# A change to a kernel

A Trainium2 kernel in Tile. Each change is traced through the code before it is run; then its result is given, and at the end why.

## The inputs

From the reference program:

~~~python
D_MODEL = 1024
BATCH = 1
SEQ = 512
DEPTH = 2
HEAD_DIM = 64
N_A_LAYERS = DEPTH // 2
N_B_LAYERS = DEPTH - N_A_LAYERS
MEM_LEN = 256
MEM_HEADS = 4
MEM_W = MEM_HEADS * HEAD_DIM
RWKV_HEADS = (D_MODEL - MEM_W) // HEAD_DIM
RWKV_W = RWKV_HEADS * HEAD_DIM
DECAY_LORA = 64
AAA_LORA = 64
GATE_LORA = 128
RWKV_SHIFT_W = 3 * RWKV_W + DECAY_LORA + AAA_LORA + GATE_LORA
A_IN_W = RWKV_SHIFT_W + MEM_W
DIL_GROUPS = ((128, 1), (512, 4), (2048, 16))
DIL_GROUP_HEADS = 4
DIL_HEADS = len(DIL_GROUPS) * DIL_GROUP_HEADS
DIL_W = DIL_HEADS * HEAD_DIM
DIL_OUT_W = DIL_GROUP_HEADS * HEAD_DIM
BLOCK = 128
NUM_BUCKETS = 32
MAX_DISTANCE = 2048
D_FF = 2816
NORM_EPS = 1e-6
LNX_EPS = 64e-5
NEG_INF = -1e30
kernel_name = 'yoco_rwkv7_dilated_macaron_hybrid'
~~~

The reference program's inputs, by name, type and shape:

~~~text
x: float32 [1, 512, 1024]
mem: float32 [1, 256, 1024]
ffn_pre_norm: float32 [2, 1024]
ffn_pre_w_in: float32 [2, 1024, 5632]
ffn_pre_w_out: float32 [2, 2816, 1024]
mix_norm: float32 [2, 1024]
ffn_post_norm: float32 [2, 1024]
ffn_post_w_in: float32 [2, 1024, 5632]
ffn_post_w_out: float32 [2, 2816, 1024]
mem_norm: float32 [2, 1024]
mem_w_kv: float32 [2, 1024, 512]
mem_q_norm: float32 [2, 64]
mem_k_norm: float32 [2, 64]
a_w_in: float32 [1, 1024, 2816]
a_shift_mu: float32 [1, 2560]
a_w0: float32 [1, 768]
a_w_up: float32 [1, 64, 768]
a_a0: float32 [1, 768]
a_a_up: float32 [1, 64, 768]
a_g_up: float32 [1, 128, 768]
a_kk_scale: float32 [1, 768]
a_k_a: float32 [1, 768]
a_r_k: float32 [1, 12, 64]
a_lnx_g: float32 [1, 768]
a_lnx_b: float32 [1, 768]
a_w_out: float32 [1, 1024, 1024]
b_w_q: float32 [1, 1024, 1024]
b_q_norm: float32 [1, 64]
b_w_out: float32 [1, 512, 1024]
kv_norm: float32 [1024]
kv_w: float32 [1024, 1536]
kv_k_norm: float32 [64]
rel_bias: float32 [32, 12]
~~~

## The kernel

This version passes the check below. Parts that the changes do not touch are left out, as marked.

~~~python
import math
from contextlib import ExitStack, contextmanager
import numpy as np
import concourse.bass as bass
import concourse.tile as tile
from concourse import mybir
from concourse._compat import with_exitstack
F32 = mybir.dt.float32
F32R = mybir.dt.float32r
AF = mybir.ActivationFunctionType
ALU = mybir.AluOpType
AX = mybir.AxisListType
PSUM = bass.MemoryType.PSUM
P = 128
T = 512
TH = T // 2
D = 1024
KD = D // P
FF = 2816
NF = FF // P
HD = 64
NPAIR = 6
MEM = 256
C = 64
WB = 4
# ... lines 26 to 29 left out
NEG = -1e30
# ... lines 31 to 43 left out
    same = (i[:, None] // HD == i[None, :] // HD).astype(f)
    ident = np.eye(P, dtype=f)
# ... lines 46 to 52 left out
    hot, neg = np.zeros((32, 9, 256), f), np.full((12, 9, 256), NEG, f)
# ... lines 54 to 63 left out
        hot[t5_buckets(dist)[ok], v, m[ok]] = 1.0
# ... lines 65 to 84 left out
    order = np.concatenate([np.arange(2304, 2560)] + [
        np.concatenate([768 + j * P + np.arange(P), j * P + np.arange(P), 1536 + sw[j * P:(j + 1) * P]])
        for j in range(NPAIR)] + [np.arange(2560, 2816)])
# ... lines 88 to 101 left out
    vec = []
    def col(v):
        vec.append(np.asarray(v).reshape(-1, P))
        return sum(x.shape[0] for x in vec) - vec[-1].shape[0]
    at = {}
# ... lines 107 to 131 left out
    def __init__(self, net, gain, square=True, n=T, pool=None, tags=("uh", "ul"), sums="vector", place=None, later=False,
                 turns=False):
        self.net, self.gain, self.square, self.n, self.place = net, gain, square, n, place
        self.pool, self.tags, self.turns = pool or net.xp, tags, turns
        self.parts, self.acc = {}, None
        self.sums, self.later, self.left = getattr(net.nc, sums), later, []
    def add(self, x, j=None):
        net, nc, n = self.net, self.net.nc, self.n
# ... lines 140 to 152 left out
        self.parts[j] = h, l
# ... lines 154 to 157 left out
    def squares(self):
        net, nc = self.net, self.net.nc
        for x in self.left:
            sq = net.xp.tile([P, T], F32, tag="sq", bufs=3, name=net.nm("sq"))[:, :self.n]
            nc.scalar.activation(sq, x, AF.Square)
            if self.acc is not None:
                self.sums.tensor_tensor(sq, sq, self.acc, op=ALU.add)
            self.acc = sq
        self.left = []
    def rstd(self, bank):
        return self.spread(self.column(bank()), bank())
    def column(self, ps):
        net, nc, n = self.net, self.net.nc, self.n
        ps = ps[:, :n // P]
        for b in range(n // P):
            nc.tensor.matmul(ps[:, b:b + 1], self.acc[:, b * P:(b + 1) * P], net.ones[:, :1], start=True, stop=True,
                             skip_group_check=True)
        c = net.xp.tile([P, T // P], F32, tag="rcol", bufs=2, name=net.nm("rcol"))[:, :n // P]
        nc.scalar.activation(c, ps, AF.Sqrt, bias=net.eps, scale=1.0 / D)
        nc.vector.reciprocal(c, c)
        return c
    def spread(self, c, ps):
        net, nc, n = self.net, self.net.nc, self.n
        for b in range(n // P):
            nc.tensor.matmul(ps[:, b * P:(b + 1) * P], c[:, b:b + 1].broadcast_to([P, P]), net.ident, start=True,
                             stop=True, skip_group_check=True)
        r = net.xp.tile([P, T], F32, tag="rstd", bufs=2, name=net.nm("rstd"))[:, :n]
        nc.scalar.activation(r, ps[:, :n], AF.Copy)
        return r
WAIT, FREE = "wait", "free"
class Meter:
    def __init__(self):
        self.clock = dict(tensor=0.0, vector=0.0, scalar=0.0, gpsimd=0.0)
        self.written, self.read = {}, {}
        self.end = 0.0
        self.banks = set()
        self.ways, self.small = 1, False
# ... lines 195 to 234 left out
    def __init__(self, meter, name, real):
        self._meter, self._name, self._real = meter, name, real
# ... lines 237 to 245 left out
    def __init__(self, nc):
        self.meter = Meter()
        self.sync = nc.sync
        for n in self.meter.clock:
            setattr(self, n, Engine(self.meter, n, getattr(nc, n)))
def weave(meter, strands):
    live = [[0.0, None, s] for s in strands]
# ... lines 253 to 255 left out
        now = meter.clock["tensor"]
# ... lines 257 to 275 left out
def run(gen):
    for _ in gen:
        pass
class Net:
    def __init__(self, tc, ctx, ap, at):
        self.tc, self.nc, self.ap, self.at = tc, Core(tc.nc), ap, at
        self.meter = self.nc.meter
        self.cp = ctx.enter_context(tc.tile_pool(name="const", bufs=1))
        self.wp = ctx.enter_context(tc.tile_pool(name="weights", bufs=2))
        self.xp = ctx.enter_context(tc.tile_pool(name="state", bufs=1))
        self.n = 0
        self.split = 0
        self.slots = {}
    def nm(self, s):
        self.n += 1
        return f"{s}_{self.n}"
    def take(self, pool, shape, dtype, tag, bufs):
        t = pool.tile(shape, dtype, tag=tag, bufs=bufs, name=self.nm(tag))
        if pool.space == PSUM:
            self.meter.banks.add(t.tensor.name)
        self.meter.follow(self.slots.setdefault((id(pool), tag), []), bufs, t)
        return t
    def load_vectors(self):
        nc = self.nc
        self.vec = self.cp.tile(list(self.ap["vec"].shape), F32, name="vec")
# ... lines 301 to 317 left out
    def v(self, name, j=0):
        c = self.at[name] + j
        return self.vec[:, c:c + 1]
    def weight(self, src):
        nc = self.nc
        nb = src.shape[1]
        raw = self.take(self.wp, [P, WB, P], F32, "raw", 6)[:, :nb]
# ... lines 325 to 329 left out
        eng = nc.vector if self.busy_gpsimd or self.split % 2 and not self.busy_vector else nc.gpsimd
        eng.tensor_tensor(lo, raw, hi.bitcast(F32), op=ALU.subtract)
        return hi, lo
    busy_vector = busy_gpsimd = False
    ready = ()
    def plus(self, out, a, b, op=ALU.add):
        self.turn = (self.turn + 1) % 3
        (self.nc.vector if self.turn else self.nc.gpsimd).tensor_tensor(out, a, b, op=op)
    turn = 0
    def raw(self, src):
        t = self.take(self.wp, [P, WB, P], F32, "raw", 6)
        self.nc.sync.dma_start(t, src)
        return t
    def both(self, raw, eng=None):
        nb = raw.shape[1]
        hi = self.take(self.wp, [P, WB, P], F32R, "whi", 4)[:, :nb]
        lo = self.take(self.wp, [P, WB, P], F32R, "wlo", 4)[:, :nb]
# ... lines 347 to 355 stand in the diff
            for a, b in ((hi, xh), (hi, xl), (lo, xh)):
                self.nc.tensor.matmul(ps, a[:, k], b, start=first, stop=False, skip_group_check=True)
                first = False
    def dense(self, jobs, mov, side=1):
        nk = jobs[0][1].shape[1]
        for c in range(0, nk, WB):
            for g in range(0, len(jobs), side):
                two = [(ps, *self.weight(src[:, c:min(c + WB, nk)])) for ps, src in jobs[g:g + side]]
                for k in range(c, min(c + WB, nk)):
                    xh, xl = mov[k]
                    first, last = k == 0, k == nk - 1
# ... lines 367 to 371 left out
    def split_into(self, hi, lo, src, gain=None):
# ... lines 373 to 379 left out
    def add_state(self, old, j, ps, nexts, dst, scale=None, permute=False, x=None):
# ... lines 381 to 385 left out
        else:
            view = (lambda t: t.rearrange("p (i r) -> p r i", r=DIL)) if permute else (lambda t: t)
            out = x.rearrange("p (r i) -> p r i", r=DIL) if permute else x
            nc.vector.scalar_tensor_tensor(out, view(ps), 0.5, view(scale), op0=ALU.mult, op1=ALU.mult)
            nc.vector.tensor_tensor(out, out, view(old), op=ALU.add)
        for op in nexts:
            op.add(x, j)
        nc.sync.dma_start(dst[:, j], x)
    def turns(self, xin, gain, place, room):
        nc = self.nc
        vec, act = nc.vector, nc.scalar
        pool, tags, slots = place
# ... lines 398 to 441 stand in the diff
                    h = self.take(tp, [P, T], F32R, tags[m % 2], slots)
# ... lines 443 to 625 stand in the diff
        nc.scalar.activation(sq, t, AF.Square)
        yield WAIT
        ps = bank("sc")[:, :n]
        nc.tensor.matmul(ps, self.same, sq, start=True, stop=True)
        nc.scalar.activation(sq, ps, AF.Sqrt, bias=self.eps, scale=1.0 / HD)
        yield WAIT
# ... lines 632 to 638 left out
    def memory_attention(self, j, q, kv, pool, bank, out):
        nc = self.nc
        kh, vt = kv
# ... lines 642 to 682 left out
    def mixer_a(self, xin, u, kv, mid, nexts, dst, after):
        nc, tc = self.nc, self.tc
        w = self.ap["wa_in"]
        with ExitStack() as ctx:
            pool = ctx.enter_context(tc.tile_pool(name="mixa", bufs=1, reuse_waits="tile"))
            pp = ctx.enter_context(tc.tile_pool(name="psa", bufs=2, space=PSUM, reuse_waits="tile"))
            def bank(tag, shape=(P, T)):
                return self.take(pp, list(shape), F32, tag, BANKS[tag])
# ... lines 691 to 749 left out
            def memory(j):
                yield from until(lambda: len(q) > j)
                yield from self.head_norm(om[j], q[j], self.v("mq0"), self.tmp, bank, T)
                yield from until(lambda: self.made[NPAIR - 1])
                yield from self.memory_attention(j, om[j], kv, pool, bank, om[j])
# ... lines 755 to 764 left out
            def finish():
                for j in range(NPAIR):
                    yield from until(lambda: self.made[j])
                    y = self.big("y", 8)
                    yield from self.rwkv_finish(j, y)
                    ys.append(y)
# ... lines 771 to 786 left out
    def big(self, tag, bufs=1, shape=(P, T), dtype=F32):
        return self.take(self.pool, list(shape), dtype, tag, bufs)
    def tmp(self):
        return self.big("tmp", self.tmps)
    def turned(self, src):
        ps = self.bank("sc", (P, 4, P))
# ... lines 793 to 795 left out
    def rwkv_prepare(self, j):
        nc = self.nc
        vec, gp, act, pe = nc.vector, nc.gpsimd, nc.scalar, nc.tensor
# ... lines 799 to 814 left out
        vec.tensor_tensor_scan(L, self.reset, lw, 0.0, op0=ALU.mult, op1=ALU.add)
        yield WAIT
        E = self.big("E", 2, (P, NCH, C + 1))
# ... lines 818 to 823 left out
        pe.matmul(ss, self.same, sq, start=True, stop=True)
# ... lines 825 to 832 left out
        AR = self.big("AR", 2, (P, 4, 2, P))
# ... lines 834 to 836 left out
        vec.scalar_tensor_tensor(b2, ta, 1.0, kk, op0=ALU.add, op1=ALU.mult)
# ... lines 838 to 846 left out
        vec.tensor_tensor(k2, k, ta, op=ALU.mult)
        yield WAIT
        kappa = self.big("kappa")
        gp.tensor_tensor(kappa, k2, Ei, op=ALU.mult)
# ... lines 851 to 853 left out
        ps = self.turned(lambda b: v[:, b * P:(b + 1) * P])
        vt = self.big("vt", 2, (P, 4, P))
# ... lines 856 to 860 left out
        vec.tensor_tensor(bv, bon, v, op=ALU.mult)
# ... lines 862 to 865 left out
        vec, gp, act, pe = nc.vector, nc.gpsimd, nc.scalar, nc.tensor
        d = self.made[j]
        AR, beta, kappa, vt = d["AR"], d["beta"], d["kappa"], d["vt"]
# ... lines 869 to 888 left out
        gp.tensor_tensor(TT, Ab, wide(self.first), op=ALU.mult)
        gp.tensor_tensor(TT, TT, wide(self.stack), op=ALU.add)
# ... lines 891 to 920 left out
        ps = self.turned(lambda b: AR[:, b, 0])
        act.activation(SA[:, :, :, :C].rearrange("p e b u -> p b e u"), ps.rearrange("p b (e u) -> p b e u", e=2),
                       AF.Copy)
        ps = self.bank("sc", (P, 8, C))
# ... lines 925 to 932 left out
        ps = [self.bank("sc", (P, 4, P)) for _ in range(2)]
# ... lines 934 to 948 left out
        vec, gp, act, pe = nc.vector, nc.gpsimd, nc.scalar, nc.tensor
        d = self.made[j]
        E, AR, vt, bv = d["E"], d["AR"], d["vt"], d["bv"]
# ... lines 952 to 971 left out
        py = [self.bank("py", (P, 2, 4, C)) for _ in range(2)]
# ... lines 973 to 1011 left out
        pe.matmul(mean, self.same, y0, start=True, stop=True)
# ... lines 1013 to 1017 left out
        pe.matmul(var, self.same, sq, start=True, stop=True)
# ... lines 1019 to 1027 left out
        vec.tensor_tensor(y, g, y0, op=ALU.mult)
        yield WAIT
    def project_out(self, xin, parts, first, wname, bank, nexts, dst, tags=("mm",), ahead=1, room=()):
        w, olds = self.ap[wname], []
        for j in range(0, KD, 2):
# ... lines 1033 to 1037 left out
            for i in range(2):
                self.add_state(olds[j + i], j + i, ps[i], nexts, dst, x=room[j + i] if room else None)
    def reload(self, operand, src):
        for j in range(KD):
            x = self.xp.tile([P, T], F32, tag="xin", bufs=2, name=self.nm("xin"))
            self.nc.sync.dma_start(x, src[:, j])
            operand.add(x)
            yield FREE
    def bias_rows(self, rows, dst, pool, tmp, bank):
        nc = self.nc
# ... lines 1048 to 1069 stand in the diff
        with ExitStack() as ctx:
            pool = ctx.enter_context(tc.tile_pool(name="mixb", bufs=1, reuse_waits="tile"))
            pp = ctx.enter_context(tc.tile_pool(name="psb", bufs=2, space=PSUM, reuse_waits="tile"))
            def bank(tag, shape=(P, T)):
                return self.take(pp, list(shape), F32, tag, BANKS[tag])
            self.bank, self.pool, self.tmps, self.probs = bank, pool, 7, ("mpr", 2)
            bias = pool.tile([P, 4, 9, P], F32, name="bias")
            base = bdram[0:1, 0:1, 0:1]
            for j in range(4):
                nc.sync.dma_start(bias[:, j], bass.AP(tensor=base.tensor, offset=base.offset + j * 9 * 256 + 127,
# ... lines 1080 to 1083 left out
            kh = pool.tile([P, 6, T], F32, name="kh")
            vt = pool.tile([P, 4, 768], F32, name="vt")
# ... lines 1086 to 1184 left out
            def memory():
                for j in range(2):
                    yield from until(lambda: ("q", 6 + j) in done)
                    qs = self.tmp()
                    yield from self.head_norm(qs, q[6 + j], self.v("mq1"), self.tmp, bank, T)
                    yield from self.memory_attention(j, qs, kv, pool, bank, om[2 + j])
                    remembered.append(j)
            def operands(ks):
                out = []
                for k in ks:
                    out.append(tuple(ukv.pool.tile([P, T], F32R, tag=t, bufs=KD, name=self.nm(t)) for t in ukv.tags))
# ... lines 1196 to 1202 left out
            run(self.project_out(mid, operands([0, 1]), 2, "wb_out", bank, nexts, dst, ("py", "mm", "sc", "sc"), 3, q))
            self.busy_vector = False
            after()
def trunk(tc, at, ap, out):
    nc = tc.nc
    with ExitStack() as ctx:
        net = Net(tc, ctx, ap, at)
        dram = ctx.enter_context(tc.tile_pool(name="scratch", bufs=1, space=bass.MemoryType.DRAM))
        xd = [dram.tile([P, KD, T], F32, name=f"xd{i}") for i in range(7)]
        rdram = dram.tile([12, 9 * 256], F32, name="rdram")
# ... lines 1213 to 1234 stand in the diff
            kv += [p.tile([P, 2, MEM], F32, name=net.nm("memkv")) for _ in range(2)]
            with tc.tile_pool(name="first", bufs=1, reuse_waits="tile") as pool:
                for j in (0, 2, 4, 6, 1, 3, 5, 7):
                    x = pool.tile([P, T], F32, name=net.nm("x"))
                    nc.sync.dma_start(x, ap["xT"][:, j])
# ... lines 1240 to 1257 stand in the diff
                rkv = net.ffn(xd[2], "10", op, [nxt], xd[3], place=(pool, ("kvh", "kvl"), KD))
                op, nxt = nxt, Operand(net, "g11", sums="gpsimd", later=True, turns=True)
                net.mixer_b(xd[3], op, rkv, ukv, xd[2], kv, bdram, xd[6], [nxt], xd[4], lambda: lead("11", nxt))
        net.ffn(xd[4], "11", nxt, [], out)
def kernel(**inputs):
    import concourse.bacc as bacc
    from concourse.bass_utils import run_bass_kernel_spmd
    arrays, at = pack(**{k: np.asarray(v) for k, v in inputs.items()})
    nc = bacc.Bacc("TRN2", target_bir_lowering=False, num_devices=1, dynamic_dma_scratch_size=1024)
    ap = {n: nc.dram_tensor(n, a.shape, mybir.dt.from_np(a.dtype), kind="ExternalInput").ap()
# ... lines 1268 to 1274 left out
~~~

## The check

Each version is built for the chip and then run in the instruction-level simulator with its race detector on. The run must end, and the outputs must be finite and agree with the reference within bounds. A version can fail by a data race, a semaphore race, a deadlock, NaN or inf, wrong values, a read of memory that it has not written, or a refusal by the build. The simulator fills memory that was never written with NaN and refuses most reads of bytes that still belong to an earlier tile. Tile gives a tile its slot at its first write; tiles of one tag take their slots in the order in which the code first writes them, while other ready work may be reordered; a deadlock over slots is found when the kernel is built.

## Change 1, to the kernel above

~~~diff
--- before.py
+++ after.py
@@ -347,9 +347,11 @@
         self.nc.scalar.activation(hi, raw, AF.Copy)
         (eng or self.nc.vector).tensor_tensor(lo, raw, hi.bitcast(F32), op=ALU.subtract)
         return hi, lo
+    def begins(self, which):
+        w1 = self.ap[f"w1_{which}"]
+        return [w1[m + i * NF][:, :WB] for m in range(2) for i in range(2)]
     def lead(self, which):
-        w1 = self.ap[f"w1_{which}"]
-        return [self.both(self.raw(w1[m + i * NF][:, :WB])) for m in range(2) for i in range(2)]
+        return [self.both(self.raw(w)) for w in self.begins(which)]
     def product(self, ps, w, movs, first):
         hi, lo = w
         for k, (xh, xl) in enumerate(movs):
@@ -398,44 +400,58 @@
         t2, t3, t4 = [], [], []
         def pair():
             return [self.take(pool, [P, 2, TH], F32R, t, slots) for t in tags]
-        def split(h, l, src):
-            act.activation(h, src, AF.Copy)
-            self.plus(l, src, h.bitcast(F32), ALU.subtract)
-            return h, l
-        for i in range(KD // 2):
-            a, b = (room(i, q).rearrange("p (s u) -> p s u", s=2) for q in range(2))
-            for q, x in enumerate((a, b)):
-                nc.sync.dma_start(x, xin[:, 2 * i + q].rearrange("p (s u) -> p s u", s=2))
+        def step(i, a, b):
             g = self.v(gain, 2 * i + 1)
             act.activation(a, a, AF.Copy, scale=self.v(gain, 2 * i))
+            yield
             vec.scalar_tensor_tensor(b[:, 1], b[:, 1], g, a[:, 1], op0=ALU.mult, op1=ALU.subtract)
             vec.tensor_tensor(a[:, 0], b[:, 1], a[:, 0], op=ALU.add)
             vec.scalar_tensor_tensor(b[:, 0], b[:, 0], g, a[:, 0], op0=ALU.mult, op1=ALU.subtract)
-            h, l = split(*pair(), b)
+            yield
+            h, l = pair()
             t4.append((h[:, 0], l[:, 0]))
             t3.append((h[:, 1], l[:, 1]))
             if i % 2 == 0:
-                two = pair()
-            t2.append(split(two[0][:, i % 2], two[1][:, i % 2], a[:, 0]))
-        return t2, t3, t4
-    def ffn(self, xin, which, u, nexts, dst, permute=False, second=None, place=None):
+                both.extend(pair())
+            h2, l2 = (t[:, i % 2] for t in both[-2:])
+            t2.append((h2, l2))
+            act.activation(h, b, AF.Copy)
+            act.activation(h2, a[:, 0], AF.Copy)
+            yield
+            vec.tensor_tensor(l, b, h.bitcast(F32), op=ALU.subtract)
+            vec.tensor_tensor(l2, a[:, 0], h2.bitcast(F32), op=ALU.subtract)
+        both = []
+        rooms = [[room(i, q).rearrange("p (s u) -> p s u", s=2) for q in range(2)] for i in range(KD // 2)]
+        for i, r in enumerate(rooms):
+            for q, x in enumerate(r):
+                nc.sync.dma_start(x, xin[:, 2 * i + q].rearrange("p (s u) -> p s u", s=2))
+        return t2, t3, t4, [step(i, *rooms[i]) for i in range(KD // 2)]
+    def ffn(self, xin, which, u, nexts, dst, permute=False, second=None, place=None, follow=None):
         nc, tc = self.nc, self.tc
-        vec, act, gp = nc.vector, nc.scalar, nc.gpsimd
+        vec, act, gp, pe = nc.vector, nc.scalar, nc.gpsimd, nc.tensor
         w1, w2 = self.ap[f"w1_{which}"], self.ap[f"w2_{which}"]
         sub = ALU.subtract
         with ExitStack() as ctx:
             hp = ctx.enter_context(tc.tile_pool(name=self.nm("ffn"), bufs=1, reuse_waits="tile"))
             pp = ctx.enter_context(tc.tile_pool(name=self.nm("ffnps"), bufs=1, space=PSUM, reuse_waits="tile"))
-            ctx.enter_context(tc.manual_schedule(engines={mybir.EngineType.PE}))
+            ctx.enter_context(tc.manual_schedule())
             tp, tags, slots = place or (hp, ("th", "tl"), 7)
             def bank():
-                return self.take(pp, [P, 2, TH], F32, "fps", 6)
+                return self.take(pp, [P, T], F32, "fps", 6)
             def extra(tag=None):
                 return self.take(pp, [P, T], F32, "ex", 2)
+            def two(t):
+                return t.rearrange("p (s u) -> p s u", s=2)
             def tile_g():
-                return self.take(hp, [P, 2, TH], F32, "g", 7)
-            def split_hidden():
+                return self.take(hp, [P, 2, TH], F32, "g", 6)
+            def tmp():
+                return self.take(hp, [P, MEM], F32, "mt", 6)
+            raw_h = [self.take(hp, [P, 2, T], F32, "h", NF // 2 + 1) for _ in range(NF // 2)]
+            hh = []
+            def split_hidden(eng):
                 m = len(hh)
+                if m == NF:
+                    return
                 if m < NF - 2 * slots:
                     h = self.take(hp, [P, T], F32R, "hh", NF - 2 * slots)
                 else:
@@ -443,183 +459,278 @@
                 if m % 2 == 0:
                     self.low = self.take(hp, [P, 2, T], F32R, "h", NF // 2 + 1)
                 x = raw_h[m // 2][:, m % 2]
+                low = self.low[:, m % 2]
                 act.activation(h, x, AF.Copy)
-                gp.tensor_tensor(self.low[:, m % 2], x, h.bitcast(F32), op=sub)
-                hh.append((h, self.low[:, m % 2]))
-            def tmp():
-                return self.take(hp, [P, MEM], F32, "mt", 6)
-            raw_h = [self.take(hp, [P, 2, T], F32, "h", NF // 2 + 1) for _ in range(NF // 2)]
-            hh = []
-            S = hp.tile([P, 11, WB, P], F32, name=self.nm("S"))
+                soon(1, lambda: eng.tensor_tensor(low, x, h.bitcast(F32), op=sub))
+                hh.append((h, low))
             b11, t1 = ([tuple(t[:, s] for t in u.parts[k]) for k in range(0, KD, 2)] for s in (slice(0, TH), slice(TH, T)))
             b21, b22 = ([tuple(t[:, s] for t in u.parts[k]) for k in range(1, KD, 2)] for s in (slice(0, TH), slice(TH, T)))
-            class Quarters:
+            halves = {0: [u.parts[k] for k in range(0, KD, 2)], 1: [u.parts[k] for k in range(1, KD, 2)]}
+            form = {1: ("11", b11), 2: ("12", b21), 3: ("S4", b22), 5: ("S1", t1)}
+            rs = []
+            def quarter(m, n):
+                src = w1[m + NF * (n[0] == "2")]
+                return src[:, WB:] if n[1] == "2" else src[:, :WB]
+            class Job:
+                def __init__(j, src, movs, ps, first=False, then=None):
+                    j.src, j.movs, j.ps, j.first, j.then = src, movs, ps, first, then
+                    j.t = j.m = None
+                def load(j):
+                    if not callable(j.src):
+                        nb = j.src.shape[1]
+                        j.t = self.take(self.wp, [P, WB, P], F32, "raw", 6)[:, :nb]
+                        nc.sync.dma_start(j.t, j.src)
+                def both(j):
+                    j.w = self.both(j.src() if callable(j.src) else j.t)
+                def run(j):
+                    movs = j.movs() if callable(j.movs) else j.movs
+                    self.product(j.ps(), j.w, movs, j.first)
+            def lazily(make):
+                have = []
+                def get():
+                    if not have:
+                        have.append(make())
+                    return have[0]
+                return get
+            class Pair:
+                def __init__(q, p):
+                    q.p = p
+                    q.S = {}
+                    q.X, q.Y, q.Z = (lazily(lambda: two(bank())) for _ in range(3))
+                def need(q, i, n):
+                    t = self.take(hp, [P, WB, P], F32, "sraw", 6)
+                    nc.sync.dma_start(t, quarter(2 * q.p + i, n))
+                    q.S[i, n] = t
+                def sum(q, i, n):
+                    a, b, op = {"S1": ("21", "22", ALU.add), "S2": ("S1", "11", sub), "S3": ("11", "21", sub),
+                                "S4": ("12", "S2", sub)}[n]
+                    t = self.take(hp, [P, WB, P], F32, "S", 6)
+                    gp.tensor_tensor(t, q.S[i, a], q.S[i, b], op=op)
+                    q.S[i, n] = t
+                def jobs(q, n):
+                    name, _ = form.get(n, ({4: "22", 6: "S2", 7: "S3"}.get(n), None))
+                    get = {1: q.X, 2: q.X, 6: q.Y, 7: q.Y, 4: q.Y, 5: q.Z, 3: q.Z}[n]
+                    def one(i):
+                        src = (lambda: q.S[i, name]) if name[0] == "S" else quarter(2 * q.p + i, name)
+                        return Job(src, lambda: form[n][1], lambda: get()[:, i], n in (1, 5, 6) and i == 0,
+                                   (lambda: q.then(n)) if i else None)
+                    two = [one(0), one(1)]
+                    for i, j in enumerate(two):
+                        j.m = 2 * q.p + i
+                    return two
+                def then(q, n):
+                    h = raw_h[q.p]
+                    if n == 1:
+                        q.s1 = tile_g()
+                        act.activation(q.s1, q.X(), AF.Copy)
+                    elif n == 6:
+                        q.s2 = tile_g()
+                        vec.tensor_tensor(q.s2, q.Y(), q.s1, op=ALU.add)
+                    elif n == 7:
+                        q.s3 = tile_g()
+                        vec.tensor_tensor(q.s3, q.Y(), q.s1, op=ALU.add)
+                        vec.tensor_tensor(q.s3, q.Z(), q.s3, op=ALU.add)
+                    elif n == 2:
+                        q.g = tile_g()
+                        vec.tensor_tensor(q.g, q.X(), rs[0], op=ALU.mult)
+                        soon(1, lambda: act.activation(q.g, q.g, AF.Silu))
+                    elif n == 4:
+                        vec.tensor_tensor(q.s1, q.Y(), q.s1, op=ALU.add)
+                        vec.tensor_tensor(h[:, :, :TH], q.s1, q.g, op=ALU.mult)
+                    elif n == 3:
+                        g = q.s2
+                        vec.tensor_tensor(g, q.Z(), g, op=ALU.add)
+                        vec.tensor_tensor(g, g, rs[1], op=ALU.mult)
+                        soon(1, lambda: act.activation(g, g, AF.Silu))
+                        soon(2, lambda: vec.tensor_tensor(h[:, :, TH:], q.s3, g, op=ALU.mult))
+            class Whole:
                 def __init__(q, m):
-                    q.m, q.have = m, {}
-                def raw(q, n):
-                    if n not in q.have:
-                        src = w1[q.m + NF * (n[0] == "2")]
-                        src = src[:, WB:] if n[1] == "2" else src[:, :WB]
-                        if n == "22":
-                            q.have[n] = S[:, 8 + self.fourth % 3]
-                            self.fourth += 1
-                            nc.sync.dma_start(q.have[n], src)
-                        else:
-                            q.have[n] = self.raw(src)
-                    return q.have[n]
-                def sums(q):
-                    at = [S[:, (self.eighth + i) % 8] for i in range(3)]
-                    self.eighth += 3
-                    s1, s2, s3 = at
-                    gp.tensor_tensor(s1, q.raw("21"), q.raw("22"), op=ALU.add)
-                    gp.tensor_tensor(s2, s1, q.raw("11"), op=sub)
-                    gp.tensor_tensor(s3, q.raw("11"), q.raw("21"), op=sub)
-                    q.have.update(S1=s1, S2=s2, S3=s3)
-                def last(q):
-                    s4 = S[:, self.eighth % 8]
-                    self.eighth += 1
-                    gp.tensor_tensor(s4, q.raw("12"), q.have["S2"], op=sub)
-                    q.have["S4"] = s4
-            self.fourth = self.eighth = 0
-            form = {1: ("11", b11), 2: ("12", b21), 3: ("S4", b22), 5: ("S1", t1)}
-            quarters, banks, tiles = {}, {}, {}
-            rs = []
-            def step(n, p):
-                if p not in quarters:
-                    quarters[p] = [Quarters(2 * p + i) for i in range(2)]
-                    banks[p] = [bank() for _ in range(3)]
-                    tiles[p] = {}
-                X, Y, Z = banks[p]
-                d = tiles[p]
-                ps = {1: X, 2: X, 6: Y, 7: Y, 4: Y, 5: Z, 3: Z}[n]
-                name, movs = form[n]
-                for q in quarters[p]:
-                    if n == 5:
-                        q.sums()
-                    if n == 2:
-                        q.last()
-                for i, q in enumerate(quarters[p]):
-                    w = self.both(q.have[name] if name[0] == "S" else q.raw(name), gp if n == 4 else vec)
-                    self.product(ps[:, i], w, movs, n in (1, 5, 6) and i == 0)
-                if n == 1:
-                    d["s1"] = tile_g()
-                    act.activation(d["s1"], X, AF.Copy)
-                elif n == 6:
-                    d["s2"] = tile_g()
-                    vec.tensor_tensor(d["s2"], Y, d["s1"], op=ALU.add)
-                elif n == 7:
-                    d["s3"] = tile_g()
-                    vec.tensor_tensor(d["s3"], Y, d["s1"], op=ALU.add)
-                    vec.tensor_tensor(d["s3"], Z, d["s3"], op=ALU.add)
-                elif n == 2:
-                    g = d["g"] = tile_g()
-                    vec.tensor_tensor(g, X, rs[0], op=ALU.mult)
-                    act.activation(g, g, AF.Silu)
-                elif n == 4:
-                    vec.tensor_tensor(d["s1"], Y, d["s1"], op=ALU.add)
-                    vec.tensor_tensor(raw_h[p][:, :, :TH], d["s1"], d["g"], op=ALU.mult)
-                elif n == 3:
-                    g = d["s2"]
-                    vec.tensor_tensor(g, Z, g, op=ALU.add)
-                    vec.tensor_tensor(g, g, rs[1], op=ALU.mult)
-                    act.activation(g, g, AF.Silu)
-                    vec.tensor_tensor(raw_h[p][:, :, TH:], d["s3"], g, op=ALU.mult)
-            whole = [bank().rearrange("p s u -> p (s u)") for _ in range(4)]
-            early = [tile_g() for _ in range(2)]
-            mine = [w1[m + i * NF] for m in range(2) for i in range(2)]
-            begun = self.ready or self.lead(which)
+                    q.m = m
+                    q.ps = [lazily(bank) for _ in range(2)]
+                    q.early = lazily(tile_g)
+                def job(q, i, odd):
+                    src = quarter(q.m, f"{i + 1}{odd + 1}")
+                    job = Job(src, halves[odd], q.ps[i], not odd, lambda: (q.finish if odd else q.copy)(i))
+                    job.m = q.m
+                    return job
+                def jobs(q):
+                    return [q.job(i, odd) for odd in range(2) for i in range(2)]
+                def copy(q, i):
+                    act.activation(q.early()[:, i], q.ps[i]()[:, :TH], AF.Copy)
+                def finish(q, i):
+                    ps, e, h = q.ps[i](), q.early()[:, i], raw_h[q.m // 2][:, q.m % 2]
+                    vec.tensor_tensor(e, ps[:, TH:], e, op=ALU.add)
+                    if not rs:
+                        waiting.append(lambda: q.gated(i, ps, e, h))
+                    else:
+                        q.gated(i, ps, e, h)
+                def gated(q, i, ps, e, h):
+                    if i == 0:
+                        vec.tensor_tensor(h[:, :TH], ps[:, :TH], r[:, :TH], op=ALU.mult)
+                        vec.tensor_tensor(h[:, TH:], e, r[:, TH:], op=ALU.mult)
+                        soon(1, lambda: act.activation(h, h, AF.Silu))
+                    else:
+                        def last():
+                            vec.tensor_tensor(h[:, :TH], ps[:, :TH], h[:, :TH], op=ALU.mult)
+                            vec.tensor_tensor(h[:, TH:], e, h[:, TH:], op=ALU.mult)
+                        soon(1, last)
+            waiting, now = [], [0]
+            def soon(n, f):
+                mark(now[0] + n, f)
+            first = [Whole(m) for m in range(2)]
+            seven = [p for p in range(1, NF // 2) if p % 2 == 1 and p < NF // 2 - 1]
+            others = [j for p in range(1, NF // 2) if p not in seven for m in (2 * p, 2 * p + 1) for j in Whole(m).jobs()]
+            evens = [q.job(i, 0) for q in first for i in range(2)]
+            jobs = evens + [q.job(i, 1) for q in first for i in range(2)]
+            marks = {}
+            def mark(at, f):
+                marks.setdefault(at, []).append(f)
+            order = (1, 5, 2, 6, 7, 4, 3)
+            starts = {}
+            for p in seven:
+                q = Pair(p)
+                for n in order:
+                    starts[p, n] = len(jobs)
+                    jobs += q.jobs(n)
+                    if others:
+                        jobs.append(others.pop(0))
+                at = starts[p, 1]
+                for i in range(2):
+                    for n, d in (("21", -6), ("22", -6), ("11", -4), ("12", 5)):
+                        mark(at + d + i, lambda q=q, i=i, n=n: q.need(i, n))
+                    for n, d in (("S1", -2 + i), ("S2", 1 + 2 * i), ("S3", 2 + 2 * i), ("S4", 8 + 2 * i)):
+                        mark(at + d, lambda q=q, i=i, n=n: q.sum(i, n))
+            last_turn = starts[seven[-1], 3]
+            jobs += others
+            n1 = len(jobs)
+            there = {m: max(c for c, j in enumerate(jobs) if j.m == m) + 3 for m in range(NF)}
+            at = 0
+            for m in range(NF):
+                early = m < NF - 2 * slots
+                at = max(at + (10 if early else m % 2), there[m], 0 if early else last_turn)
+                mark(at, lambda e=gp if early or m % 2 else vec: split_hidden(e))
+            before, products, after = second(tmp, extra) if second else ((), [], ())
+            outs = []
+            for j in range(KD):
+                if j == 2:
+                    jobs += [Job(*x) for x in products]
+                    behind = len(jobs) + 1
+                get = lazily(bank)
+                def old(j=j):
+                    t = self.xp.tile([P, T], F32, tag="xin", bufs=2, name=self.nm("xin"))
+                    nc.sync.dma_start(t, xin[:, j])
+                    outs.append(t)
+                def then(j=j, get=get):
+                    self.add_state(outs[j], j, get(), nexts, dst, r, permute)
+                mark(len(jobs) - 4, old)
+                for c in range(0, NF, WB):
+                    src = w2[j][:, c:min(c + WB, NF)]
+                    jobs.append(Job(src, lambda c=c: hh[c:c + WB], get, c == 0, then if c + WB >= NF else None))
+            tail = [Job(w, None, None) for w in self.begins(follow)] if follow else []
+            before, after = iter(before), iter(after)
+            ahead, loads = 3, 8
+            ready = self.ready or self.lead(which)
             self.ready = ()
-            odd = [self.raw(w[:, WB:]) for w in mine]
-            for k in range(0, KD, 2):
-                for ps, w in zip(whole, begun):
-                    self.product(ps, [t[:, k // 2:k // 2 + 1] for t in w], [u.parts[k]], k == 0)
-            with tc.high_priority(offset=150):
-                for n, ps in enumerate(whole):
-                    act.activation(early[n // 2][:, n % 2], ps[:, :TH], AF.Copy)
-                odd = [self.both(w) for w in odd]
-            t2, t3, t4 = self.turns(xin, f"g{which}", (tp, tags, slots), lambda i, q: raw_h[NF // 2 - 1 - i][:, q])
-            form.update({4: ("22", t4), 6: ("S2", t2), 7: ("S3", t3)})
-            for n, ps in enumerate(whole):
-                self.product(ps, odd[n], [u.parts[k] for k in range(1, KD, 2)], False)
-                e = early[n // 2][:, n % 2]
-                vec.tensor_tensor(e, ps[:, TH:], e, op=ALU.add)
-                if n == 0:
+            for j, w in zip(evens, ready):
+                j.w = w
+            r = None
+            last = len(jobs)
+            jobs += tail
+            coming, raws = jobs[4:], []
+            def load(c):
+                while coming and jobs.index(coming[0]) <= c and len(raws) < 6:
+                    j = coming.pop(0)
+                    j.load()
+                    if j.t is not None:
+                        raws.append(j)
+            def both(j):
+                j.both()
+                if j in raws:
+                    raws.remove(j)
+            for c, j in enumerate(jobs):
+                load(c + loads)
+                now[0] = c
+                if 4 <= c < last:
+                    j.run()
+                for f in marks.get(c, ()):
+                    f()
+                if c == 0:
+                    for a in (0, 2):
+                        for k in range(WB):
+                            for j2 in evens[a:a + 2]:
+                                self.product(j2.ps(), [t[:, k:k + 1] for t in j2.w], halves[0][k:k + 1], k == 0)
+                        for j2 in evens[a:a + 2]:
+                            j2.then()
+                        for x in jobs[4 + a:6 + a]:
+                            both(x)
+                    continue
+                if c < 4:
+                    continue
+                if c + ahead < len(jobs) and c + ahead >= 8:
+                    both(jobs[c + ahead])
+                if j.then:
+                    j.then()
+                if c == 5:
+                    t2, t3, t4, steps = self.turns(xin, f"g{which}", (tp, tags, slots),
+                                                   lambda i, q: raw_h[NF // 2 - 1 - i][:, q])
+                    form.update({4: ("22", t4), 6: ("S2", t2), 7: ("S3", t3)})
                     column = u.column(extra())
-                elif n == 2:
+                elif 5 < c < 16:
+                    for i in range(KD // 2):
+                        if 0 <= c - 6 - 2 * i < 4:
+                            next(steps[i], None)
+                if c == 7:
                     r = u.spread(column, extra())
-            rs += [r[:, s].unsqueeze(1).broadcast_to([P, 2, TH]) for s in (slice(0, TH), slice(TH, T))]
-            for n, ps in enumerate(whole):
-                e, h = early[n // 2][:, n % 2], raw_h[0][:, n // 2]
-                if n % 2 == 0:
-                    vec.tensor_tensor(h[:, :TH], ps[:, :TH], r[:, :TH], op=ALU.mult)
-                    vec.tensor_tensor(h[:, TH:], e, r[:, TH:], op=ALU.mult)
-                    act.activation(h, h, AF.Silu)
-                else:
-                    vec.tensor_tensor(h[:, :TH], ps[:, :TH], h[:, :TH], op=ALU.mult)
-                    vec.tensor_tensor(h[:, TH:], e, h[:, TH:], op=ALU.mult)
-            step(1, 1)
-            step(5, 1)
-            order = [(n, p) if n > 0 else (-n, p + 1) for p in range(1, NF // 2) for n in (6, -1, 7, 2, 4, -5, 3)]
-            order = [x for x in order if x[1] < NF // 2]
-            last = (6, NF // 2 - 1)
-            order.remove(last)
-            order.insert(order.index((3, NF // 2 - 2)), last)
-            for n, p in order:
-                step(n, p)
-                if p > 2 and n == 4:
-                    split_hidden()
-            side = second(tmp, extra) if second else iter(())
-            self.busy_gpsimd = True
-            while len(hh) < NF:
-                split_hidden()
+                    for f in waiting:
+                        f()
+                    waiting.clear()
+                    rs += [r[:, s].unsqueeze(1).broadcast_to([P, 2, TH]) for s in (slice(0, TH), slice(TH, T))]
+                if c > n1:
+                    next(before, None)
+                if c > behind:
+                    next(after, None)
+            run(after)
+            self.ready = [j.w for j in tail]
+        return r
+    def memory(self, layer, tmp, bank, place, out):
+        nc = self.nc
+        w = self.ap[f"wmem_{layer}"]
+        u = Operand(self, f"gmem{layer}", n=MEM, place=place)
+        have, ps = {}, {}
+        def before():
             for j in range(KD):
-                ps = bank().rearrange("p s u -> p (s u)")
-                old = self.xp.tile([P, T], F32, tag="xin", bufs=2, name=self.nm("xin"))
-                nc.sync.dma_start(old, xin[:, j])
-                for _ in self.dense([(ps, w2[j])], hh):
-                    next(side, None)
-                self.add_state(old, j, ps, nexts, dst, r, permute)
-            run(side)
-            self.busy_gpsimd = False
-        return r
-    def memory_operand(self, layer, tmp, bank, place, to):
-        nc = self.nc
-        u = Operand(self, f"gmem{layer}", n=MEM, place=place)
-        for j in range(KD):
-            x = tmp()
-            nc.sync.dma_start(x, self.ap["memT"][:, j])
-            u.add(x)
-            yield WAIT
-        to.append(u)
-        for _ in range(8):
-            yield FREE
-        c = u.column(bank("sc"))
-        for _ in range(8):
-            yield FREE
-        to.append(u.spread(c, bank("sc")))
-        yield FREE
-    def memory_kv(self, layer, tmp, bank, operand, out):
-        nc = self.nc
-        u, r, w = *operand, self.ap[f"wmem_{layer}"]
-        kh, vt = out
-        ts = []
-        for j in (0, 2):
-            ps = bank("mm")
-            for i in range(2):
-                yield from self.dense([(ps[:, i * MEM:(i + 1) * MEM], w[j + i])], u.parts)
-            for i in range(2):
-                ts.append(tmp())
-                nc.vector.tensor_tensor(ts[-1], ps[:, i * MEM:(i + 1) * MEM], r, op=ALU.mult)
-        for j, t in enumerate(ts):
-            if j < 2:
-                yield from self.head_norm(kh[:, j], t, self.v(f"mk{layer}"), tmp, bank, MEM)
-            else:
-                yield WAIT
-                tp = bank("sc")[:, :MEM]
+                x = tmp()
+                nc.sync.dma_start(x, self.ap["memT"][:, j])
+                u.add(x)
+                yield
+            for _ in range(3):
+                yield
+            c = u.column(bank())
+            yield
+            yield
+            have["r"] = u.spread(c, bank())
+        def at(j):
+            if j // 2 not in ps:
+                ps[j // 2] = bank()
+            return ps[j // 2][:, j % 2 * MEM:(j % 2 + 1) * MEM]
+        def leave(pair):
+            for j in pair:
+                have[j] = tmp()
+                nc.vector.tensor_tensor(have[j], at(j), have["r"], op=ALU.mult)
+        products = [(w[j][:, c:c + WB], lambda c=c: [u.parts[k] for k in range(c, c + WB)], lambda j=j: at(j),
+                     c == 0 and j % 2 == 0, (lambda j=j: leave((j - 1, j))) if c and j % 2 else None)
+                    for j in range(4) for c in range(0, KD, WB)]
+        def after():
+            kh, vt = out
+            for j in range(2):
+                yield from self.head_norm(kh[:, j], have[j], self.v(f"mk{layer}"), tmp, lambda t: bank(), MEM)
+            for j in range(2):
+                tp = bank()[:, :MEM]
                 for b in range(2):
-                    nc.tensor.transpose(tp[:, b * P:(b + 1) * P], t[:, b * P:(b + 1) * P], self.ident)
-                nc.scalar.activation(vt[:, :, (j - 2) * P:(j - 1) * P], tp.rearrange("p (b u) -> p b u", u=P), AF.Copy)
-                yield FREE
+                    nc.tensor.transpose(tp[:, b * P:(b + 1) * P], have[2 + j][:, b * P:(b + 1) * P], self.ident)
+                nc.scalar.activation(vt[:, :, j * P:(j + 1) * P], tp.rearrange("p (b u) -> p b u", u=P), AF.Copy)
+                yield
+        return before(), products, after()
     def head_norm(self, out, t, gain, tmp, bank, n):
         nc = self.nc
         sq = tmp()
@@ -1048,22 +1159,33 @@
         n = 9 * 256
         rel = pool.tile([32, 12], F32, tag="rel", bufs=1, name="rel")
         nc.sync.dma_start(rel, self.ap["rel"])
-        for c in range(0, n, TH):
+        parts = []
+        def part(c):
             hot, neg = tmp()[:32], tmp()[:12]
             nc.sync.dma_start(hot, self.ap["hot"][:, c:c + TH])
             nc.sync.dma_start(neg, self.ap["neg"][:, c:c + TH])
+            parts.append((hot, neg))
+        part(0)
+        yield FREE
+        for c in range(0, n, TH):
+            if c + TH < n:
+                part(c + TH)
             yield FREE
+            hot, neg = parts.pop(0)
             ps = bank("sc")[:12, :TH]
             nc.tensor.matmul(ps, rel, hot, start=True, stop=True)
             nc.vector.tensor_tensor(neg, neg, ps, op=ALU.add)
+            yield FREE
             nc.sync.dma_start(rows[:, c:c + TH], neg)
+        for _ in range(4):
             yield FREE
         for h, v, n in [x for j in range(4) for x in ((j, 0, 7), (4 + j, 7, 1), (8 + j, 8, 1))]:
             for _ in range(n):
                 nc.sync.dma_start(dst[:, h % 4, v * 256:(v + 1) * 256],
                                   rows[h:h + 1, v * 256:(v + 1) * 256].broadcast_to([P, 256]))
                 v += 1
-                yield FREE
+                if v % 3 == 0:
+                    yield FREE
     def mixer_b(self, xin, u, rkv, ukv, src, kv, bdram, mid, nexts, dst, after):
         nc, tc = self.nc, self.tc
         wq, wkv = self.ap["wb_q"], self.ap["w_kv"]
@@ -1213,22 +1335,26 @@
         bdram = dram.tile([P, 4, 9 * 256], F32, name="bdram")
         net.load_vectors()
         net.warm()
-        op = Operand(net, "g00", turns=True)
+        op = Operand(net, "g00", later=True, turns=True)
         def lead(which, operand):
             net.ready = net.lead(which)
             operand.squares()
-        def memory(layer):
+        def memory(layer, more=None):
             pool = tc.tile_pool(name=f"memory{layer}", bufs=1, reuse_waits="tile")
             out = []
-            def steps(tmp, bank):
-                operand, tiles = [], {}
+            def parts(tmp, bank):
+                tiles = {}
                 def place(j):
                     if j % 2 == 0:
                         tiles[j] = [net.xp.tile([P, 2, MEM], F32R, tag=t, bufs=KD, name=net.nm(t)) for t in ("uh", "ul")]
                     return tuple(t[:, j % 2] for t in tiles[j - j % 2])
-                yield from net.memory_operand(layer, tmp, bank, place, operand)
-                yield from net.memory_kv(layer, tmp, bank, operand, out)
-            return pool, out, steps
+                before, products, after = net.memory(layer, tmp, bank, place, out)
+                def rest():
+                    yield from after
+                    if more:
+                        yield from more(tmp, lambda t: bank())
+                return before, products, rest()
+            return pool, out, parts
         nxt = Operand(net, "g0m")
         pool, kv, steps = memory(0)
         with pool as p:
@@ -1240,18 +1366,18 @@
                     if j == 0:
                         net.ready = net.lead("00")
                     op.add(x, j)
+                op.squares()
             net.load_constants()
             net.ffn(ap["xT"], "00", op, [nxt], xd[0], second=steps)
             op, nxt = nxt, Operand(net, "g01", sums="gpsimd", later=True, turns=True)
             net.mixer_a(xd[0], op, kv, xd[5], [nxt], xd[1], lambda: lead("01", nxt))
         op, nxt = nxt, Operand(net, "g10", turns=True)
-        pool, kv, steps = memory(1)
+        pool, kv, steps = memory(1, lambda tmp, bank: net.bias_rows(rdram, bdram, kvpool[0], tmp, bank))
+        kvpool = []
         with pool as p:
+            kvpool.append(p)
             kv += [p.tile([P, 2, MEM], F32, name=net.nm("memkv")) for _ in range(2)]
-            def both(tmp, bank):
-                yield from steps(tmp, bank)
-                yield from net.bias_rows(rdram, bdram, p, tmp, bank)
-            net.ffn(xd[1], "01", op, [nxt], xd[2], permute=True, second=both)
+            net.ffn(xd[1], "01", op, [nxt], xd[2], permute=True, second=steps, follow="10")
             op, nxt = nxt, Operand(net, "g1m")
             with tc.tile_pool(name="shared", bufs=1, reuse_waits="tile") as pool:
                 ukv = Operand(net, "gkv", square=False, pool=pool, tags=("kvh", "kvl"))
~~~

### Trace

1. Hunks in order.
- `begins` returns the four first-half slices and `lead` maps over it.
- `turns` becomes generators `step(i, a, b)`; tags th/tl, rooms in `raw_h[10-i]`.
- `ffn`: `manual_schedule()` loses its engine list. "fps" is [P,T], bufs 6; "g" goes 7 to 6; `S` [P,11,WB,P] becomes tags "sraw" 6 and "S" 6. A flat `jobs` list gets `marks`; weights split 3 ahead and loads run up to 8 ahead; `follow` leaves the next weights.
- `memory` returns before, products, after, on tags "mt" and "ex".
- `bias_rows` loads one part ahead.
- `trunk`: `later=True` for g00, an explicit `op.squares()`, `kvpool`, `follow="10"`.

2. Space. Old S is 11*2048 = 22528 B per partition. New sraw plus S is 12*2048 = 24576 B, and g drops 2048 B. The net change is 0. PSUM stays 6 + 2 = 8 banks.

3. Job numbering. `evens` are 0..3 and the odd halves 4..7. `seven` = 1,3,5,7,9; `others` has 5*2*4 = 40 jobs. Each pair contributes 14 + 7 = 21, so starts are 8, 29, 50, 71, 92. Five others remain, so n1 = 8+105+5 = 118. `last_turn` = 92+18 = 110.

4. Does `turns` deliver in time? It is called at c=5. `0 <= c - 6 - 2*i < 4` gives i=0 c=6..9 and i=3 c=12..15, four `next` calls for three yields plus the end. The first use of t2 is n=6 at jobs 17,18; t3 at 20, t4 at 23. All four entries exist by c=14 and the last low half is written at 15. `both[-2:]` for i=1 is the pair made at i=0. The th writes follow the order h then h2, the tl writes l then l2.

5. Sums, pair 1 (at=8). 21 and 22 load at 2,3; 11 at 4,5; S1 at 6,7; S2 at 9,11; S3 at 10,12; 12 at 13,14; S4 at 16,18. Splits come at job-3: S1 at 8,9; S2 at 14,15; S3 at 17,18; S4 at 23,24. Each sum precedes its split. sraw: six tiles, all released by S3 at c=12, before 12 loads at 13. Next pair loads at 23, after S4 at 18. S: six written by c=12; S1[0] is released after its split (8) and S2 (9), before S4 at 16. Next S1 is at 27, after 24. The last pair has the same offsets.

6. Weight rings. whi/wlo have 4 slots. At c=0 the products of evens 0,1 precede `both` of jobs 4,5, and evens 2,3 precede 6,7. From c=5, `both(jobs[c + ahead])` follows `j.run()`, so c+1..c+3 are live. The tail holds exactly four after the final run. `len(raws) < 6` matches raw's six; `coming` is in order, so the job being split has always been loaded.

7. PSUM. Four banks are held from c=0; X is the fifth at 8; the first four are released by the marks at 8, so the other job at 10 has room. Later X/Z or Y/Z plus two Whole banks make at most 4 or 5. Start flags: `n in (1, 5, 6) and i == 0` clears the bank's bits; i=1 then overwrites disjoint columns. The Trainium skill's "PSUM — Partial Sum Buffer" states that a matmul without `first_mm` overwrites where the bit is clear. n=2, 7, 4, 3 accumulate. s3 reads Z after n=5 only, since 3 is last, as the old order had it.

8. g with 6: s1 at+1..at+16, g at+7..at+16, s2 at+10..at+21, s3 at+13..at+21, one early at a time. That is 5; the next s1 is at+22. The two initial early tiles end at 8, before s1 at 9.

9. Can `split_hidden` read a half not yet written? For a pair, n=3 `then` runs at c=27 and `soon(2, ...)` writes h[:, :, TH:] at 29, while `there[2]` = 26+3 = 29 and the pre-registered mark would run first in that list. The actual slot is `at + 10`: m=0 at 10, m=1 at 20, m=2 at max(30,29)=30, one later. m=6 is at 70 against 50 (110 with slots 8). m=14 at 113 against 89+3. m=18 at 115 while its write is at 113. The collision at equal c never occurs. m=20 is at 116 (write 114), m=21 at 120 (write 118). Job 123 reads hh[20:22]; low of m=21 is written at 121.

10. Tag "h", 12 slots: room for 11 raw plus low0 at c=11. low1 at 31 comes after raw_h[0] is released by m=1's subtract at 21. low2 at 51 follows m=3 at 41. In the late group, low5 (m=10, marks 112) follows m=9's subtract earlier in the same list. Each low i comes after raw_h[i-1] is finished. th/tl: six turn tiles each, last read by n=4 at 107,108; the late h tiles start at 110. Seven (or eight) per tag fit.

11. r before use: c=5 column, c=7 spread, then `waiting` runs. marks[8] holds silu (i=0) before `last` (i=1). rs is filled at 7, first read at 15. Tile `r` is SBUF, so each Vector op has one PSUM input. The gpsimd operations in these hunks touch only SBUF.

12. Outputs. xin, 2 slots: j loads at start-4 and is released at start+5; j+2 loads at start+8 or later. Products are jobs 130..137. `before` is stepped from 119: adds 119..126, column 130, spread 132. `leave((0,1))` at 133 reads have["r"], set at 132. ex: ps[0] from 130 to 133, column and spread use the other; ps[1] at 134. uh/ul: u's last read is 117, memory takes 4 from 119; nxt takes 2 by 129 and the rest from 143, after memory's last product at 137. sq: two accumulators plus one new tile, 3.

13. mt: four have tiles plus head_norm's, as the old ts. bias_rows holds two pairs, 4 of 6; neg's store is emitted before the following pair is requested. `part` uses [P,MEM] and TH = 256. `run(after)` drains the rest.

14. `squares` for g00 runs inside the "first" pool while every x tile is separate, before the column at c=5. The body of `add` is left out, but `later=True` already serves g01 and g11.

15. Under a full manual schedule, does any engine wait on something issued later? For the tags they examined, steps 5 to 12 found every release ahead of its reuse in program order, so emission order itself is likely a valid order and no cycle forms.

16. No fault emerges. The riskiest new access is `split_hidden` reading h[:, TH:] written by `soon(2, ...)`; `at = max(at + (10 if early else m % 2), there[m], ...)` puts m=2 at 30, after 29. The remaining doubt is in left-out lines such as `add_state` and `Operand.add`. The forecast is a pass.

Verdict before the run: it passes the check (chance of passing: 82 in 100).

### Result

The version passed the check.

## Why change 1 passed

A near version deadlocked:

~~~text
DeadlockException: Deadlock detected!
Tile raw_237_1053 (needed by I-1054, InstDMACopy from kernel.py::480) is waiting for a slot of tag 'raw' of pool 'weights' (bufs=6); all of that tag's slots are held by raw_201_889, raw_207_918, raw_213_946, raw_221_976, raw_228_1003, raw_234_1031.
Tile h_231_1020 (needed by I-1046, InstTensorTensor from kernel.py::240) is waiting for a slot of tag 'h' of pool 'ffn_51' (bufs=12); all of that tag's slots are held by h_189_850, h_192_855, h_198_878, h_204_906, h_210_935, h_217_964, h_225_994, h_56_216, h_60_220, h_61_221, h_62_222, h_63_223.
[cut]
~~~

From that version to this one (the hunks that bear on the fault; 14 others are left out):

~~~diff
--- before.py
+++ after.py
@@ -473,5 +475,5 @@
                 def __init__(j, src, movs, ps, first=False, then=None):
                     j.src, j.movs, j.ps, j.first, j.then = src, movs, ps, first, then
-                    j.t = None
+                    j.t = j.m = None
                 def load(j):
                     if not callable(j.src):
@@ -513,5 +515,8 @@
                         return Job(src, lambda: form[n][1], lambda: get()[:, i], n in (1, 5, 6) and i == 0,
                                    (lambda: q.then(n)) if i else None)
-                    return [one(0), one(1)]
+                    two = [one(0), one(1)]
+                    for i, j in enumerate(two):
+                        j.m = 2 * q.p + i
+                    return two
                 def then(q, n):
                     h = raw_h[q.p]
@@ -546,5 +551,7 @@
                 def job(q, i, odd):
                     src = quarter(q.m, f"{i + 1}{odd + 1}")
-                    return Job(src, halves[odd], q.ps[i], not odd, lambda: (q.finish if odd else q.copy)(i))
+                    job = Job(src, halves[odd], q.ps[i], not odd, lambda: (q.finish if odd else q.copy)(i))
+                    job.m = q.m
+                    return job
                 def jobs(q):
                     return [q.job(i, odd) for odd in range(2) for i in range(2)]
@@ -572,5 +579,5 @@
                 mark(now[0] + n, f)
             first = [Whole(m) for m in range(2)]
-            seven = [1]
+            seven = [p for p in range(1, NF // 2) if p % 2 == 1 and p < NF // 2 - 1]
             others = [j for p in range(1, NF // 2) if p not in seven for m in (2 * p, 2 * p + 1) for j in Whole(m).jobs()]
             evens = [q.job(i, 0) for q in first for i in range(2)]
@@ -594,22 +601,17 @@
                     for n, d in (("S1", -2 + i), ("S2", 1 + 2 * i), ("S3", 2 + 2 * i), ("S4", 8 + 2 * i)):
                         mark(at + d, lambda q=q, i=i, n=n: q.sum(i, n))
-            n1x = len(jobs) + 32
-            last_turn = max(starts.values(), default=n1x)
+            last_turn = starts[seven[-1], 3]
             jobs += others
             n1 = len(jobs)
-            for p in range((NF - 2 * slots) // 2):
-                for i in range(2):
-                    mark(len(evens) + 22 * (p + 1) + 10 * i, lambda: split_hidden(gp))
-            rest = [lambda i=i: split_hidden(vec if i % 2 else gp) for i in range(2 * slots)]
-            at = last_turn
-            while rest:
-                mark(at, rest.pop(0))
-                if rest and at < n1:
-                    mark(at, rest.pop(0))
-                at += 1
+            there = {m: max(c for c, j in enumerate(jobs) if j.m == m) + 3 for m in range(NF)}
+            at = 0
+            for m in range(NF):
+                early = m < NF - 2 * slots
+                at = max(at + (10 if early else m % 2), there[m], 0 if early else last_turn)
+                mark(at, lambda e=gp if early or m % 2 else vec: split_hidden(e))
             before, products, after = second(tmp, extra) if second else ((), [], ())
             outs = []
             for j in range(KD):
-                if j == 3:
+                if j == 2:
                     jobs += [Job(*x) for x in products]
                     behind = len(jobs) + 1
~~~

The riskiest place is tag "h": twelve slots for eleven `raw_h` tiles and eleven low tiles. The rule, from the check's text and the message, is that a tile gets its slot at first write and a full tag must wait. Under `manual_schedule()` a low tile whose first write finds all twelve slots held must therefore follow the end of an older raw tile.

The passing lines compute this: `there[m]` is the last job of m plus 3, and late splits start at `starts[seven[-1], 3]`, job 110. Low0 is first written at 11, low1 at 31 and low2 at 51. Every later low comes after the previous raw pair is split.

The near version had `seven = [1]`, so `max(starts.values(), ...)` gave 26. Two splits were then marked per job, and the fifteenth, m=14, came at job 32. `raw_h[3]` gets its first write in that same job; its first half (m=6) is finished only at 34 and its second half (m=7) at 38.

The subtract for the eighth low tile is on Vector at 33, ahead of Vector's remaining writes to `raw_h[3]`. The message fits: seven newer h tiles and five old ones (h_56, h_60 to h_63) hold all twelve slots, and h_231, which an `InstTensorTensor` needs, waits for one of them. Likely h_56 is `raw_h[3]` and h_60 to h_63 are `raw_h[7]` to `raw_h[10]`, the rooms of `turns`. The full "raw" tag is likely a consequence, since the message is cut.

The trace in hindsight. The forecast was right. Steps 9 and 10 decided it: they dated each split against the last write of its half, and each low tile against the raw tile it replaces. Recounted, n1 = 118, `last_turn` = 110, m=2 splits at 30 after a write at 29, and m=21 at 120 after 118.



Step 15 draws its conclusion from steps 5 to 12. Step 14 rests on the left-out body of `add`, and step 13 takes `head_norm`'s tiles over from the old code, partly unprinted. The pass settles both doubts, and the one about `add_state`, for the build and the simulator. Nothing here was run on a chip.

To carry over. When work is placed at fixed job numbers under a manual schedule, recompute for each tile that shares a tag the job of its first write and the job that frees the slot it needs, especially after the list of jobs changes length or kind.
